# A change to a kernel

A Trainium2 kernel in Tile for eight cores. Each change is traced through the code before it is run; then its result is given, and at the end why.

## The reference

~~~python
import math
import jax, jax.numpy as jnp
from jax import lax
import numpy as np
D_MODEL = 1024
BATCH = 1
SEQ = 1024
DEPTH = 1
MIX_WIDTH = D_MODEL
ATTN_WIDTH = MIX_WIDTH // 2
POOL_WIDTH = MIX_WIDTH - ATTN_WIDTH
N_DIFF_HEADS = 4
DIFF_HEAD_DIM = ATTN_WIDTH // N_DIFF_HEADS // 2
DIFF_V_DIM = 2 * DIFF_HEAD_DIM
POOL_WINDOWS = (2, 4, 8, 16)
N_POOL_GROUPS = len(POOL_WINDOWS)
POOL_GROUP_DIM = POOL_WIDTH // N_POOL_GROUPS
IN_WIDTH = 3 * ATTN_WIDTH + POOL_WIDTH
FF_MULTIPLE = 256
D_FF = ((8 * D_MODEL + 3 * FF_MULTIPLE - 1) // (3 * FF_MULTIPLE)) * FF_MULTIPLE
Q_BLOCK = 128
NORM_EPS = 1e-5
kernel_name = "hymba_diffattn_multiscale_pool_block"
def rms_norm(x, g):
    xf = x.astype(jnp.float32)
    y = xf * lax.rsqrt(jnp.mean(xf * xf, axis=-1, keepdims=True) + NORM_EPS)
    return (y * g.astype(jnp.float32)).astype(x.dtype)
def lambda_init(layer):
    return 0.8 - 0.6 * math.exp(-0.3 * layer)
def diff_attention(q, k, v, lam):
    seq = q.shape[1]
    scale = DIFF_HEAD_DIM ** -0.5
    q1 = jnp.transpose(q[:, :, :, 0, :], (0, 2, 1, 3)) * scale
    q2 = jnp.transpose(q[:, :, :, 1, :], (0, 2, 1, 3)) * scale
    k1 = jnp.transpose(k[:, :, :, 0, :], (0, 2, 1, 3))
    k2 = jnp.transpose(k[:, :, :, 1, :], (0, 2, 1, 3))
    vh = jnp.transpose(v, (0, 2, 1, 3)).astype(jnp.float32)
    outs = []
    for blk in range(seq // Q_BLOCK):
        start = blk * Q_BLOCK
        end = start + Q_BLOCK
        mask = jnp.arange(end)[None, :] <= (start + jnp.arange(Q_BLOCK))[:, None]
        s1 = jnp.einsum('bhqd,bhkd->bhqk', q1[:, :, start:end], k1[:, :, :end]).astype(jnp.float32)
        s2 = jnp.einsum('bhqd,bhkd->bhqk', q2[:, :, start:end], k2[:, :, :end]).astype(jnp.float32)
        s1 = jnp.where(mask, s1, -jnp.inf)
        s2 = jnp.where(mask, s2, -jnp.inf)
        attn = jax.nn.softmax(s1, axis=-1) - lam * jax.nn.softmax(s2, axis=-1)
        outs.append(jnp.einsum('bhqk,bhkv->bhqv', attn, vh[:, :, :end]))
    o = jnp.concatenate(outs, axis=2)
    return jnp.transpose(o, (0, 2, 1, 3)).astype(v.dtype)
def causal_multiscale_pool(u, pool_w, pool_scale):
    seq = u.shape[1]
    pos_count = (jnp.arange(seq) + 1)[None, :, None]
    ys = []
    for g, w in enumerate(POOL_WINDOWS):
        ug = u[..., g * POOL_GROUP_DIM:(g + 1) * POOL_GROUP_DIM].astype(jnp.float32)
        cs = jnp.cumsum(ug, axis=1)
        prev = jnp.pad(cs, ((0, 0), (w, 0), (0, 0)))[:, :seq]
        count = jnp.minimum(pos_count, w).astype(jnp.float32)
        resid = (cs - prev) / count - ug
        ys.append(jnp.einsum('bsc,cd->bsd', resid, pool_w[g].astype(jnp.float32)))
    y = jnp.concatenate(ys, axis=-1) * pool_scale.astype(jnp.float32)
    return y.astype(u.dtype)
def setup_float32(seed: int = 0) -> dict:
    key = jax.random.key(0)
    ks = jax.random.split(key, 14)
    f32 = jnp.float32
    def nrm(k, shape, fan_in):
        return jax.random.normal(k, shape, f32) * (fan_in ** -0.5)
    def gain(k, shape):
        return 1.0 + 0.02 * jax.random.normal(k, shape, f32)
    return {
        "x": jax.random.normal(ks[0], (BATCH, SEQ, D_MODEL), f32),
        "norm1_g": gain(ks[1], (DEPTH, D_MODEL)),
        "w_in": nrm(ks[2], (DEPTH, D_MODEL, IN_WIDTH), D_MODEL),
        "lam_qk": 0.1 * jax.random.normal(ks[3], (DEPTH, 4, DIFF_HEAD_DIM), f32),
        "subln_g": gain(ks[4], (DEPTH, DIFF_V_DIM)),
        "pool_w": nrm(ks[5], (DEPTH, N_POOL_GROUPS, POOL_GROUP_DIM, POOL_GROUP_DIM), POOL_GROUP_DIM),
        "pool_scale": gain(ks[6], (DEPTH, POOL_WIDTH)),
        "w_out": nrm(ks[7], (DEPTH, MIX_WIDTH, D_MODEL), MIX_WIDTH),
        "norm2_g": gain(ks[8], (DEPTH, D_MODEL)),
        "w_gate": nrm(ks[9], (DEPTH, D_MODEL, D_FF), D_MODEL),
        "w_up": nrm(ks[10], (DEPTH, D_MODEL, D_FF), D_MODEL),
        "w_down": nrm(ks[11], (DEPTH, D_FF, D_MODEL), D_FF),
        "final_g": gain(ks[12], (D_MODEL,)),
    }
def reference_float32(x, norm1_g, w_in, lam_qk, subln_g, pool_w, pool_scale, w_out,
              norm2_g, w_gate, w_up, w_down, final_g):
    bsz, seq, _ = x.shape
    for layer in range(DEPTH):
        lam0 = lambda_init(layer)
        h = rms_norm(x, norm1_g[layer])
        proj = jnp.einsum('bsd,de->bse', h, w_in[layer])
        q = proj[..., :ATTN_WIDTH].reshape(bsz, seq, N_DIFF_HEADS, 2, DIFF_HEAD_DIM)
        k = proj[..., ATTN_WIDTH:2 * ATTN_WIDTH].reshape(bsz, seq, N_DIFF_HEADS, 2, DIFF_HEAD_DIM)
        v = proj[..., 2 * ATTN_WIDTH:3 * ATTN_WIDTH].reshape(bsz, seq, N_DIFF_HEADS, DIFF_V_DIM)
        u = proj[..., 3 * ATTN_WIDTH:]
        lq = lam_qk[layer].astype(jnp.float32)
        lam = (jnp.exp(jnp.sum(lq[0] * lq[1])) - jnp.exp(jnp.sum(lq[2] * lq[3])) + lam0)
        a = diff_attention(q, k, v, lam)
        a = (rms_norm(a, subln_g[layer]) * (1.0 - lam0)).reshape(bsz, seq, ATTN_WIDTH)
        p = causal_multiscale_pool(u, pool_w[layer], pool_scale[layer])
        mixed = jnp.concatenate([a, p], axis=-1)
        x = x + jnp.einsum('bse,ed->bsd', mixed, w_out[layer])
        h2 = rms_norm(x, norm2_g[layer])
        gate = jnp.einsum('bsd,df->bsf', h2, w_gate[layer])
        up = jnp.einsum('bsd,df->bsf', h2, w_up[layer])
        x = x + jnp.einsum('bsf,fd->bsd', jax.nn.silu(gate) * up, w_down[layer])
    return rms_norm(x, final_g)
_drawn_inputs = setup_float32
def setup_float32(seed=0):
    import zlib
    import numpy as np
    out = dict(_drawn_inputs(seed))
    spreads = {}
    factors = {'lam_qk': 8.0, 'subln_g': 5.884, 'pool_scale': 5.288, 'norm2_g': 5.004, 'final_g': 2.894}
    for name, (base, spread) in spreads.items():
        noise = np.random.default_rng([zlib.crc32(name.encode()), seed]).standard_normal(out[name].shape)
        drawn = base * np.exp(spread * noise) if base else spread * noise
        out[name] = __import__('jax').numpy.asarray(drawn.astype(out[name].dtype))
    for name, factor in factors.items():
        out[name] = (out[name] * factor).astype(out[name].dtype)
    return out
def setup_inputs():
    return {k: jnp.asarray(v).astype(jnp.bfloat16) for k, v in setup_float32(0).items()}
def reference(**inputs):
    out = reference_float32(**{k: v.astype(jnp.float32) for k, v in inputs.items()})
    return jax.tree.map(lambda v: v.astype(jnp.bfloat16), out)
~~~

## The kernel

This version passes the check below.

~~~python
import numpy as np
import concourse.bass as bass
from concourse import mybir
from concourse.libnrt import PhysicalAddress, get_dma_mask_from_physical, logical_to_physical_core_id
BF = mybir.dt.bfloat16
F32 = mybir.dt.float32
ACT = mybir.ActivationFunctionType
ALU = mybir.AluOpType
POOL = mybir.EngineType.Pool
GROUPS = [list(range(8))]
NT = 8
KD = 8
FT = 11
EPS = 1e-5
LAM0 = 0.8 - 0.6
ARMS = 256
def input_shard_spec():
    return {
        "w_gate": (None, None, "hbm"),
        "w_up": (None, None, "hbm"),
        "w_down": (None, "hbm", None),
    }
def _phys(arm, rank):
    return logical_to_physical_core_id(
        arm.logical - arm.logical % 8 + rank, arm.node_id_4, trn_type="TRN2")
def _route(arm, rank):
    ph = _phys(arm, rank)
    return PhysicalAddress.from_phys(ph), get_dma_mask_from_physical(arm.pa.phys, ph)
def _pair_send(tc, cc, dst, src, sem):
    for arm in tc.SwitchCoreId([POOL], n=ARMS):
        pa, mask = _route(arm, (arm.logical % 8) ^ 1)
        cc.remote_dma(dst, src, remote_sem=sem, pid=pa.pnc, routing_id=pa.rid, dma_engine_mask=mask)
    cc.wait_inc(sem, 16, acquire=[dst])
def _root_send(tc, cc, dst_of, src, sem, whole):
    for arm in tc.SwitchCoreId([POOL], n=ARMS):
        me = arm.logical % 8
        pa, mask = _route(arm, 0)
        cc.remote_dma(dst_of(me), src, remote_sem=sem, pid=pa.pnc, routing_id=pa.rid, dma_engine_mask=mask)
        if me == 0:
            total = sum(
                bin(get_dma_mask_from_physical(_phys(arm, q), arm.pa.phys)).count("1") for q in range(8))
            cc.wait_inc(sem, total, acquire=[whole])
def kernel(tc, ins, outs):
    nc = tc.nc
    out = outs[0]
    pid = nc.partition_id()
    x = ins["x"]
    w_in = ins["w_in"]
    v = nc.vector
    s = nc.scalar
    pe = nc.tensor
    with tc.sbuf_pool(name="sb", bufs=1) as sb, tc.psum_pool(name="ps", bufs=2) as ps, \
            tc.sbuf_pool(name="wk", bufs=2) as wk:
        recvA = sb.tile([128, 8, 128], BF, name="recvA")
        x2g = sb.tile([128, 2, KD, 128], BF, name="x2g")
        r2 = sb.tile([128, 2, 128], F32, name="r2")
        prec = sb.tile([128, 1024], BF, name="prec")
        xall = sb.tile([128, NT, 1024], BF, name="xall")
        fin = xall[:].rearrange("p a f -> p (a f)").rearrange("p (h a f) -> p h a f", h=2, a=8)
        ident = sb.tile([128, 128], BF, name="ident")
        mask = sb.tile([128, 128], BF, name="mask")
        ones = sb.tile([128, 128], BF, name="ones")
        nc.gpsimd.memset(ident[:], 0.0)
        nc.gpsimd.affine_select(out=ident[:], in_=ident[:], compare_op=ALU.not_equal, fill=1.0,
                                base=0, pattern=[[-1, 128]], channel_multiplier=1)
        nc.gpsimd.memset(mask[:], 0.0)
        nc.gpsimd.affine_select(out=mask[:], in_=mask[:], compare_op=ALU.is_ge, fill=-1e30,
                                base=0, pattern=[[-1, 128]], channel_multiplier=1)
        nc.gpsimd.memset(ones[:], 1.0)
        mhalf = sb.tile([128, 128], F32, name="mhalf")
        nc.gpsimd.memset(mhalf[:], -0.5)
        def rsqrt(dst, src, add_eps):
            n = src.shape[-1]
            if add_eps:
                nc.gpsimd.tensor_scalar(out=src, in0=src, scalar1=EPS, scalar2=None, op0=ALU.add)
            nc.gpsimd.tensor_tensor(out=dst, in0=src, in1=mhalf[:, 0:n], op=ALU.pow)
        icnt_np = np.zeros((8, 4, 128), np.float32)
        for c in range(8):
            for g, w in enumerate((2, 4, 8, 16)):
                icnt_np[c, g] = 1.0 / np.minimum(c * 128 + np.arange(128) + 1, w)
        icnt_dram = nc.inline_tensor(icnt_np.reshape(8, 512), name="icnt_table")
        xt = [xall[:, i, :] for i in range(NT)]
        vecs = sb.tile([21, 128], BF, name="vecs")
        wqkv = sb.tile([128, KD, 256], BF, name="wqkv")
        wu_ = sb.tile([128, KD, 512], BF, name="wu_")
        wo = sb.tile([128, 8, 1024], BF, name="wo")
        wg = sb.tile([128, KD, FT * 128], BF, name="wg")
        wup = sb.tile([128, KD, FT * 128], BF, name="wup")
        wd = sb.tile([128, FT, 1024], BF, name="wd")
        pw = sb.tile([128, 4, 128], BF, name="pw")
        lq = sb.tile([128, 4, 64], BF, name="lq")
        icnt = sb.tile([128, 4, 128], F32, name="icnt")
        gf = sb.tile([128, 1024], BF, name="gf")
        q = nc.sync
        q.dma_start(out=xt[0][:], in_=x[0, 0:128, :])
        s.dma_start(out=vecs[0:8, :], in_=ins["norm1_g"][0].rearrange("(a b) -> a b", b=128))
        s.dma_start(out=vecs[8:16, :], in_=ins["norm2_g"][0].rearrange("(a b) -> a b", b=128))
        s.dma_start(out=vecs[16:20, :], in_=ins["pool_scale"][0].rearrange("(a b) -> a b", b=128))
        s.dma_start(out=vecs[20:21, :], in_=ins["subln_g"][0].rearrange("(a b) -> a b", b=128))
        q.dma_start(out=wqkv[:, :, 0:64], in_=w_in[0, :, bass.ds(pid * 64, 64)].rearrange("(k p) c -> p k c", p=128))
        q.dma_start(out=wqkv[:, :, 64:128], in_=w_in[0, :, bass.ds(pid * 64 + 512, 64)].rearrange("(k p) c -> p k c", p=128))
        q.dma_start(out=wqkv[:, :, 128:256], in_=w_in[0, :, bass.ds((pid // 2) * 128 + 1024, 128)].rearrange("(k p) c -> p k c", p=128))
        for i in range(1, NT):
            q.dma_start(out=xt[i][:], in_=x[0, i * 128:(i + 1) * 128, :])
        q.dma_start(out=lq[:], in_=ins["lam_qk"][0].partition_broadcast(128))
        q.dma_start(out=icnt[:], in_=icnt_dram[bass.ds(pid, 1), :].rearrange("o (g t) -> (o g) t", g=4).partition_broadcast(128))
        q.dma_start(out=pw[:], in_=ins["pool_w"][0].rearrange("g c d -> c g d"))
        q.dma_start(out=wu_[:], in_=w_in[0, :, 1536:2048].rearrange("(k p) c -> p k c", p=128))
        for h in range(4):
            q.dma_start(out=wo[:, 2 * h:2 * h + 2, :], in_=ins["w_out"][0, h * 256:(h + 1) * 256, :].rearrange("(k p) c -> p k c", p=128))
        for c0, c1 in ((0, 384), (384, 768), (768, 1152), (1152, 1408)):
            for wt, src in ((wg, ins["w_gate"]), (wup, ins["w_up"])):
                q.dma_start(out=wt[:, :, c0:c1], in_=src[0, :, c0:c1].rearrange("(k p) c -> p k c", p=128))
        for a, b in ((0, 4), (4, 8), (8, 11)):
            q.dma_start(out=wd[:, a:b, :], in_=ins["w_down"][0, a * 128:b * 128, :].rearrange("(k p) c -> p k c", p=128))
        q.dma_start(out=gf[:], in_=ins["final_g"][:].partition_broadcast(128))
        with tc.collective(replica_groups=GROUPS, sems=6,
                           shared_outs=[recvA[:], x2g[:, 1], r2[:, 1], prec[:], xall[:]]) as cc:
            sA, sX, sR, sP, sF0, sF1 = cc.sems
            vt_ps = ps.tile([128, 21], BF, name="vt_ps", tag="tp")
            pe.transpose(vt_ps[:, 0:21], vecs[0:21, :], ident[0:21, 0:21])
            vt = sb.tile([128, 21], F32, name="vt")
            v.tensor_copy(out=vt[:], in_=vt_ps[:])
            sub_g = sb.tile([128, 1], F32, name="sub_g")
            v.tensor_scalar(out=sub_g[:], in0=vt[:, 20:21], scalar1=1.0 - LAM0, scalar2=None, op0=ALU.mult)
            for k in range(KD):
                v.tensor_scalar(out=wqkv[:, k, :], in0=wqkv[:, k, :], scalar1=vt[:, k:k + 1], scalar2=None, op0=ALU.mult)
            xT = sb.tile([128, KD, 16 + 1024], BF, name="xT")
            v.memset(xT[:, :, 0:16], 0.0)
            nat = sb.tile([128, NT, 384], BF, name="nat")
            nc.gpsimd.memset(nat[:, :, 0:256], 0.0)
            qkT = sb.tile([128, 2, 1024], BF, name="qkT")
            ss = sb.tile([128, NT], F32, name="ss")
            rall = sb.tile([128, 1 + NT], F32, name="rall")
            v.memset(rall[:, 0:1], 0.0)
            lsum = sb.tile([128, NT], F32, name="lsum")
            a_in = sb.tile([128, NT, 128], BF, name="a_in")
            lp = sb.tile([128, 2, 64], F32, name="lp")
            ls = sb.tile([128, 2], F32, name="ls")
            le = sb.tile([128, 2], F32, name="le")
            cs8 = sb.tile([128, 8], F32, name="cs8")
            cs = sb.tile([128, 1], F32, name="cs")
            def lam():
                lqv = lq[:].rearrange("p (a b) c -> p a b c", b=2)
                v.tensor_tensor(out=lp[:], in0=lqv[:, :, 0, :], in1=lqv[:, :, 1, :], op=ALU.mult)
                v.tensor_reduce(out=ls[:], in_=lp[:], axis=mybir.AxisListType.X, op=ALU.add)
                s.activation(out=le[:], in_=ls[:], func=ACT.Exp)
                v.memset(cs8[:], 1.0)
                t = sb.tile([128, 1], F32, name="lamt")
                v.tensor_tensor(out=t[:], in0=le[:, 1:2], in1=le[:, 0:1], op=ALU.subtract)
                v.tensor_scalar(out=cs8[:].rearrange("p (a b) -> p a b", b=2)[:, :, 1],
                                in0=cs8[:].rearrange("p (a b) -> p a b", b=2)[:, :, 1],
                                scalar1=t[:, 0:1], scalar2=LAM0, op0=ALU.mult, op1=ALU.subtract)
                v.tensor_copy(out=cs[:], in_=cs8[:, bass.ds(pid, 1)])
            def front(i):
                tok = slice(16 + i * 128, 16 + (i + 1) * 128)
                junk = wk.tile([128, 1024], BF, name="junk")
                if i in (2, 5):
                    v.scalar_tensor_tensor(out=junk[:], in0=xt[i][:], scalar=1.0 / 1024, in1=xt[i][:],
                                           op0=ALU.mult, op1=ALU.mult, accum_out=ss[:, i:i + 1])
                else:
                    s.activation(out=junk[:], in_=xt[i][:], func=ACT.Square, scale=1.0 / 32, accum_out=ss[:, i:i + 1])
                tp = ps.tile([128, KD, 128], BF, name="tp", tag="tp")
                for k in range(KD):
                    pe.transpose(tp[:, k, :], xt[i][:, k * 128:(k + 1) * 128], ident[:])
                v.tensor_copy(out=xT[:, :, tok], in_=tp[:])
                r = rall[:, 1 + i:2 + i]
                rsqrt(r, ss[:, i:i + 1], True)
                pq = ps.tile([128, 256], F32, name="pq", tag="mm")
                for k in range(KD):
                    pe.matmul(pq[:], lhsT=xT[:, k, tok], rhs=wqkv[:, k, :], start=(k == 0), stop=(k == KD - 1))
                s.activation(out=nat[:, i, 0:256].rearrange("p (a b) -> p a b", b=128)[:, :, 0:64],
                             in_=pq[:, 0:128].rearrange("p (a b) -> p a b", b=64), func=ACT.Copy, scale=r)
                s.activation(out=nat[:, i, 256:384], in_=pq[:, 128:256], func=ACT.Copy, scale=r)
                t2 = ps.tile([128, 2, 128], BF, name="t2", tag="tp")
                for a in range(2):
                    pe.transpose(t2[:, a, :], nat[:, i, a * 128:(a + 1) * 128], ident[:])
                v.tensor_copy(out=qkT[:, :, i * 128:(i + 1) * 128], in_=t2[:])
            st = {}
            def scores(i):
                n = (i + 1) * 128
                S = ps.tile([128, 1024], F32, name="S", tag="S")
                for c0 in range(0, n, 512):
                    c1 = min(n, c0 + 512)
                    diag = c1 == n
                    pe.matmul(S[:, c0:c1], lhsT=qkT[:, 0, i * 128:(i + 1) * 128], rhs=qkT[:, 1, c0:c1],
                              start=True, stop=not diag)
                    if diag:
                        pe.matmul(S[:, n - 128:n], lhsT=ident[:], rhs=mask[:], start=False, stop=True)
                nm = wk.tile([128, 1], F32, name="nm")
                v.reduce_max(out=nm[:], in_=S[:, 0:n], axis=mybir.AxisListType.X)
                v.tensor_scalar(out=nm[:], in0=nm[:], scalar1=-0.125, scalar2=None, op0=ALU.mult)
                P = wk.tile([128, 1024], BF, name="P")
                s.activation(out=P[:, 0:n], in_=S[:, 0:n], func=ACT.Exp, bias=nm[:, 0:1], scale=0.125,
                             accum_out=lsum[:, i:i + 1])
                st[i] = P
            def pv(i):
                n = i + 1
                P = st[i]
                tp = ps.tile([128, KD, 128], BF, name="tpP", tag="tp")
                for j in range(n):
                    pe.transpose(tp[:, j, :], P[:, j * 128:(j + 1) * 128], ident[:])
                PT = wk.tile([128, NT, 128], BF, name="PT")
                v.tensor_copy(out=PT[:, 0:n, :], in_=tp[:, 0:n, :])
                o = ps.tile([128, 128], F32, name="o", tag="mm")
                for j in range(n):
                    pe.matmul(o[:], lhsT=PT[:, j, :], rhs=nat[:, j, 256:384], start=(j == 0), stop=(j == n - 1))
                rl = wk.tile([128, 1], F32, name="rl")
                v.reciprocal(out=rl[:], in_=lsum[:, i:i + 1])
                v.tensor_scalar(out=a_in[:, i, :], in0=o[:], scalar1=rl[:, 0:1], scalar2=cs[:, 0:1],
                                op0=ALU.mult, op1=ALU.mult)
            front(0)
            front(1)
            scores(0)
            lam()
            for i in range(2, NT):
                front(i)
                scores(i - 1)
                pv(i - 2)
            scores(7)
            pv(6)
            pv(7)
            inc = cc.remote_dma_broadcast_einops(recvA[:], a_in[:], remote_sem=sA, rearrange="R p S f -> S p R f")
            cc.wait_inc(sA, inc, acquire=[recvA[:]])
            mixT = sb.tile([128, 8, 128], BF, name="mixT")
            xo = sb.tile([128, KD, 144], BF, name="xo")
            v.tensor_copy(out=xo[:], in_=xT[:, :, bass.ds(pid * 128, 144)])
            ro = sb.tile([128, 2], F32, name="ro")
            v.tensor_copy(out=ro[:], in_=rall[:, bass.ds(pid, 2)])
            dg = sb.tile([128, 2, 128], BF, name="dg")
            for a in range(2):
                v.tensor_scalar(out=dg[:, a, :], in0=ident[:], scalar1=ro[:, a:a + 1], scalar2=None, op0=ALU.mult)
            rb_ps = ps.tile([128, 256], F32, name="rb_ps", tag="mm")
            pe.matmul(rb_ps[:], lhsT=ones[:], rhs=dg[:].rearrange("p a b -> p (a b)"), start=True, stop=True)
            rb = sb.tile([128, 144], F32, name="rb")
            s.copy(out=rb[:], in_=rb_ps[:, 112:256])
            for k in range(KD):
                s.activation(out=wu_[:, k, :], in_=wu_[:, k, :], func=ACT.Copy, scale=vt[:, k:k + 1])
            us = sb.tile([128, 4, 144], F32, name="us")
            for hh in range(2):
                up = ps.tile([128, 2, 144], F32, name="up", tag="mm")
                for g in range(2):
                    gg = hh * 2 + g
                    for k in range(KD):
                        pe.matmul(up[:, g, :], lhsT=wu_[:, k, gg * 128:(gg + 1) * 128], rhs=xo[:, k, :],
                                  start=(k == 0), stop=(k == KD - 1))
                for g in range(2):
                    v.tensor_tensor(out=us[:, hh * 2 + g, :], in0=up[:, g, :], in1=rb[:], op=ALU.mult)
            A = [sb.tile([128, 4 - l, 144], F32, name=f"A{l}") for l in range(4)]
            v.tensor_tensor(out=A[0][:, :, 1:144], in0=us[:, :, 1:144], in1=us[:, :, 0:143], op=ALU.add)
            v.tensor_tensor(out=A[1][:, :, 3:144], in0=A[0][:, 1:, 3:144], in1=A[0][:, 1:, 1:142], op=ALU.add)
            v.tensor_tensor(out=A[2][:, :, 7:144], in0=A[1][:, 1:, 7:144], in1=A[1][:, 1:, 3:140], op=ALU.add)
            v.tensor_tensor(out=A[3][:, :, 15:144], in0=A[2][:, 1:, 15:144], in1=A[2][:, 1:, 7:136], op=ALU.add)
            res = sb.tile([128, 4, 128], F32, name="res")
            for g in range(4):
                v.tensor_tensor(out=res[:, g, :], in0=A[g][:, 0, 16:144], in1=icnt[:, g, :], op=ALU.mult)
            resb = sb.tile([128, 4, 128], BF, name="resb")
            v.tensor_tensor(out=resb[:], in0=res[:], in1=us[:, :, 16:144], op=ALU.subtract)
            pp = ps.tile([128, 4, 128], F32, name="pp", tag="mm")
            for g in range(4):
                pe.matmul(pp[:, g, :], lhsT=pw[:, g, :], rhs=resb[:, g, :], start=True, stop=True)
            for g in range(4):
                s.activation(out=mixT[:, 4 + g, :], in_=pp[:, g, :], func=ACT.Copy, scale=vt[:, 16 + g:17 + g])
            ah = sb.tile([128, 4, 128], F32, name="ah")
            rv = recvA[:].rearrange("p (h s) f -> p h s f", s=2)
            v.tensor_tensor(out=ah[:], in0=rv[:, :, 0, :], in1=rv[:, :, 1, :], op=ALU.add)
            ssh = sb.tile([128, 4], F32, name="ssh")
            an = sb.tile([128, 4, 128], BF, name="an")
            for h in range(4):
                junk = wk.tile([128, 128], BF, name="junkh")
                s.activation(out=junk[:], in_=ah[:, h, :], func=ACT.Square, scale=128.0 ** -0.5, accum_out=ssh[:, h:h + 1])
            rsqrt(ssh[:], ssh[:], True)
            for h in range(4):
                v.tensor_scalar(out=an[:, h, :], in0=ah[:, h, :], scalar1=ssh[:, h:h + 1], scalar2=None, op0=ALU.mult)
            at = ps.tile([128, 4, 128], BF, name="at", tag="tp")
            for h in range(4):
                pe.transpose(at[:, h, :], an[:, h, :], ident[:])
            v.tensor_scalar(out=mixT[:, 0:4, :], in0=at[:], scalar1=sub_g[:, 0:1], scalar2=None, op0=ALU.mult)
            x1T = sb.tile([128, KD, 128], BF, name="x1T")
            sq = sb.tile([128, KD, 128], BF, name="sq")
            xps = ps.tile([128, KD, 128], F32, name="xps", tag="S")
            for dt in range(KD):
                for n_, e in enumerate((4, 5, 6, 7, 0, 1, 2, 3)):
                    pe.matmul(xps[:, dt, :], lhsT=wo[:, e, dt * 128:(dt + 1) * 128], rhs=mixT[:, e, :],
                              start=(n_ == 0), stop=(n_ == 7))
                v.tensor_tensor(out=x1T[:, dt, :], in0=xps[:, dt, :], in1=xo[:, dt, 16:144], op=ALU.add)
                v.tensor_scalar(out=x2g[:, 0, dt, :], in0=x1T[:, dt, :], scalar1=vt[:, 8 + dt:9 + dt], scalar2=None, op0=ALU.mult)
                s.activation(out=sq[:, dt, :], in_=x1T[:, dt, :], func=ACT.Square)
            _pair_send(tc, cc, x2g[:, 1], x2g[:, 0], sX)
            s2 = ps.tile([128, 128], F32, name="s2", tag="mm")
            for dt in range(KD):
                pe.matmul(s2[:], lhsT=ones[:], rhs=sq[:, dt, :], start=(dt == 0), stop=(dt == KD - 1))
            m2 = sb.tile([128, 128], F32, name="m2")
            v.tensor_scalar(out=m2[:], in0=s2[:], scalar1=1.0 / 1024, scalar2=EPS, op0=ALU.mult, op1=ALU.add)
            rsqrt(r2[:, 0], m2[:], False)
            _pair_send(tc, cc, r2[:, 1], r2[:, 0], sR)
            actT = sb.tile([128, FT, 2, 128], BF, name="actT")
            for f in range(FT):
                gu = ps.tile([128, 2, 2, 128], F32, name="gu", tag="mm")
                for a, wt in enumerate((wg, wup)):
                    for k in range(KD):
                        pe.matmul(gu[:, a], lhsT=wt[:, k, f * 128:(f + 1) * 128], rhs=x2g[:, :, k, :],
                                  start=(k == 0), stop=(k == KD - 1))
                gs = wk.tile([128, 2, 2, 128], BF, name="gs")
                for a in range(2):
                    v.tensor_tensor(out=gs[:, a], in0=gu[:, a], in1=r2[:], op=ALU.mult)
                sg = wk.tile([128, 2, 128], BF, name="sg")
                s.activation(out=sg[:], in_=gs[:, 0], func=ACT.Silu)
                v.tensor_tensor(out=actT[:, f], in0=sg[:], in1=gs[:, 1], op=ALU.mult)
            dP = ps.tile([128, 1024], F32, name="dP", tag="S")
            psend = sb.tile([128, 1024], BF, name="psend")
            for c in range(2):
                cs_ = slice(c * 512, (c + 1) * 512)
                for f in range(FT):
                    pe.matmul(dP[:, cs_], lhsT=actT[:, f, 1], rhs=wd[:, f, cs_], start=(f == 0), stop=(f == FT - 1))
                v.tensor_copy(out=psend[:, cs_], in_=dP[:, cs_])
            _pair_send(tc, cc, prec[:], psend[:], sP)
            dO = ps.tile([128, 1024], F32, name="dO", tag="S")
            ssf = sb.tile([128, 2], F32, name="ssf")
            rf = sb.tile([128, 1], F32, name="rf")
            for c in range(2):
                cs_ = slice(c * 512, (c + 1) * 512)
                for f in range(FT):
                    pe.matmul(dO[:, cs_], lhsT=actT[:, f, 0], rhs=wd[:, f, cs_], start=(f == 0), stop=False)
                for j in range(4):
                    dt = c * 4 + j
                    pe.matmul(dO[:, dt * 128:(dt + 1) * 128], lhsT=x1T[:, dt, :], rhs=ident[:], start=False, stop=False)
                pe.matmul(dO[:, cs_], lhsT=ident[:], rhs=prec[:, cs_], start=False, stop=True)
                junk = wk.tile([128, 512], BF, name="junkf")
                s.activation(out=junk[:], in_=dO[:, cs_], func=ACT.Square, scale=1.0 / 32, accum_out=ssf[:, c:c + 1])
            v.tensor_tensor(out=rf[:], in0=ssf[:, 0:1], in1=ssf[:, 1:2], op=ALU.add)
            rsqrt(rf[:], rf[:], True)
            fo = sb.tile([128, 2, 512], BF, name="fo")
            for c, sem in ((0, sF0), (1, sF1)):
                cs_ = slice(c * 512, (c + 1) * 512)
                v.scalar_tensor_tensor(out=fo[:, c, :], in0=dO[:, cs_], scalar=rf[:, 0:1], in1=gf[:, cs_],
                                       op0=ALU.mult, op1=ALU.mult)
                _root_send(tc, cc, lambda me, c=c: fin[:, c, me, :], fo[:, c, :], sem, fin[:, c])
                nc.sync.dma_start(out=out[0].rearrange("(a p) f -> p a f", p=128)[:, :, cs_], in_=fin[:, c])
~~~

## The check

Each version is built for the chip and then run in the instruction-level simulator with its race detector on. The run must end, and the outputs must be finite and agree with the reference within bounds. A version can fail by a data race, a semaphore race, a deadlock, NaN or inf, wrong values, a read of memory that it has not written, or a refusal by the build. The simulator fills memory that was never written with NaN and refuses most reads of bytes that still belong to an earlier tile. Tile gives a tile its slot at its first write; tiles of one tag take their slots in the order in which the code first writes them, while other ready work may be reordered; a deadlock over slots is found when the kernel is built.

## Change 1, to the kernel above

~~~diff
--- before.py
+++ after.py
@@ -56,7 +56,19 @@
         r2 = sb.tile([128, 2, 128], F32, name="r2")
         prec = sb.tile([128, 1024], BF, name="prec")
         xall = sb.tile([128, NT, 1024], BF, name="xall")
-        fin = xall[:].rearrange("p a f -> p (a f)").rearrange("p (h a f) -> p h a f", h=2, a=8)
+        fin = sb.tile([128, 2, 8, 512], BF, name="fin")
+        xflat = xall[:].rearrange("p a f -> p (a f)")
+        used = [0]
+        def late(*shape):
+            n = int(np.prod(shape))
+            ap = xflat[:, used[0]:used[0] + n]
+            used[0] += n
+            assert used[0] <= NT * 1024
+            if len(shape) == 2:
+                return ap.rearrange("p (a b) -> p a b", a=shape[0])
+            if len(shape) == 3:
+                return ap.rearrange("p (a b c) -> p a b c", a=shape[0], b=shape[1])
+            return ap
         ident = sb.tile([128, 128], BF, name="ident")
         mask = sb.tile([128, 128], BF, name="mask")
         ones = sb.tile([128, 128], BF, name="ones")
@@ -90,7 +102,8 @@
         pw = sb.tile([128, 4, 128], BF, name="pw")
         lq = sb.tile([128, 4, 64], BF, name="lq")
         icnt = sb.tile([128, 4, 128], F32, name="icnt")
-        gf = sb.tile([128, 1024], BF, name="gf")
+        gf = late(1024)
+        v.memset(fin[:], 0.0)
         q = nc.sync
         q.dma_start(out=xt[0][:], in_=x[0, 0:128, :])
         s.dma_start(out=vecs[0:8, :], in_=ins["norm1_g"][0].rearrange("(a b) -> a b", b=128))
@@ -113,9 +126,9 @@
                 q.dma_start(out=wt[:, :, c0:c1], in_=src[0, :, c0:c1].rearrange("(k p) c -> p k c", p=128))
         for a, b in ((0, 4), (4, 8), (8, 11)):
             q.dma_start(out=wd[:, a:b, :], in_=ins["w_down"][0, a * 128:b * 128, :].rearrange("(k p) c -> p k c", p=128))
-        q.dma_start(out=gf[:], in_=ins["final_g"][:].partition_broadcast(128))
+        q.dma_start(out=gf, in_=ins["final_g"][:].partition_broadcast(128))
         with tc.collective(replica_groups=GROUPS, sems=6,
-                           shared_outs=[recvA[:], x2g[:, 1], r2[:, 1], prec[:], xall[:]]) as cc:
+                           shared_outs=[recvA[:], x2g[:, 1], r2[:, 1], prec[:], fin[:]]) as cc:
             sA, sX, sR, sP, sF0, sF1 = cc.sems
             vt_ps = ps.tile([128, 21], BF, name="vt_ps", tag="tp")
             pe.transpose(vt_ps[:, 0:21], vecs[0:21, :], ident[0:21, 0:21])
@@ -152,8 +165,8 @@
                                 in0=cs8[:].rearrange("p (a b) -> p a b", b=2)[:, :, 1],
                                 scalar1=t[:, 0:1], scalar2=LAM0, op0=ALU.mult, op1=ALU.subtract)
                 v.tensor_copy(out=cs[:], in_=cs8[:, bass.ds(pid, 1)])
-            def front(i):
-                tok = slice(16 + i * 128, 16 + (i + 1) * 128)
+            tps, pqs, Ps, PTs = {}, {}, {}, {}
+            def f_tr(i):
                 junk = wk.tile([128, 1024], BF, name="junk")
                 if i in (2, 5):
                     v.scalar_tensor_tensor(out=junk[:], in0=xt[i][:], scalar=1.0 / 1024, in1=xt[i][:],
@@ -163,20 +176,22 @@
                 tp = ps.tile([128, KD, 128], BF, name="tp", tag="tp")
                 for k in range(KD):
                     pe.transpose(tp[:, k, :], xt[i][:, k * 128:(k + 1) * 128], ident[:])
-                v.tensor_copy(out=xT[:, :, tok], in_=tp[:])
+                v.tensor_copy(out=xT[:, :, 16 + i * 128:16 + (i + 1) * 128], in_=tp[:])
+                rsqrt(rall[:, 1 + i:2 + i], ss[:, i:i + 1], True)
+            def f_proj(i):
+                tok = slice(16 + i * 128, 16 + (i + 1) * 128)
                 r = rall[:, 1 + i:2 + i]
-                rsqrt(r, ss[:, i:i + 1], True)
                 pq = ps.tile([128, 256], F32, name="pq", tag="mm")
                 for k in range(KD):
                     pe.matmul(pq[:], lhsT=xT[:, k, tok], rhs=wqkv[:, k, :], start=(k == 0), stop=(k == KD - 1))
                 s.activation(out=nat[:, i, 0:256].rearrange("p (a b) -> p a b", b=128)[:, :, 0:64],
                              in_=pq[:, 0:128].rearrange("p (a b) -> p a b", b=64), func=ACT.Copy, scale=r)
                 s.activation(out=nat[:, i, 256:384], in_=pq[:, 128:256], func=ACT.Copy, scale=r)
+            def f_qk(i):
                 t2 = ps.tile([128, 2, 128], BF, name="t2", tag="tp")
                 for a in range(2):
                     pe.transpose(t2[:, a, :], nat[:, i, a * 128:(a + 1) * 128], ident[:])
                 v.tensor_copy(out=qkT[:, :, i * 128:(i + 1) * 128], in_=t2[:])
-            st = {}
             def scores(i):
                 n = (i + 1) * 128
                 S = ps.tile([128, 1024], F32, name="S", tag="S")
@@ -193,33 +208,40 @@
                 P = wk.tile([128, 1024], BF, name="P")
                 s.activation(out=P[:, 0:n], in_=S[:, 0:n], func=ACT.Exp, bias=nm[:, 0:1], scale=0.125,
                              accum_out=lsum[:, i:i + 1])
-                st[i] = P
-            def pv(i):
+                Ps[i] = P
+            def pv_t(i):
                 n = i + 1
-                P = st[i]
                 tp = ps.tile([128, KD, 128], BF, name="tpP", tag="tp")
                 for j in range(n):
-                    pe.transpose(tp[:, j, :], P[:, j * 128:(j + 1) * 128], ident[:])
+                    pe.transpose(tp[:, j, :], Ps[i][:, j * 128:(j + 1) * 128], ident[:])
                 PT = wk.tile([128, NT, 128], BF, name="PT")
                 v.tensor_copy(out=PT[:, 0:n, :], in_=tp[:, 0:n, :])
+                PTs[i] = PT
+            def pv_m(i):
+                n = i + 1
                 o = ps.tile([128, 128], F32, name="o", tag="mm")
                 for j in range(n):
-                    pe.matmul(o[:], lhsT=PT[:, j, :], rhs=nat[:, j, 256:384], start=(j == 0), stop=(j == n - 1))
+                    pe.matmul(o[:], lhsT=PTs[i][:, j, :], rhs=nat[:, j, 256:384], start=(j == 0), stop=(j == n - 1))
                 rl = wk.tile([128, 1], F32, name="rl")
                 v.reciprocal(out=rl[:], in_=lsum[:, i:i + 1])
                 v.tensor_scalar(out=a_in[:, i, :], in0=o[:], scalar1=rl[:, 0:1], scalar2=cs[:, 0:1],
                                 op0=ALU.mult, op1=ALU.mult)
-            front(0)
-            front(1)
-            scores(0)
-            lam()
-            for i in range(2, NT):
-                front(i)
-                scores(i - 1)
-                pv(i - 2)
-            scores(7)
-            pv(6)
-            pv(7)
+            f_tr(0)
+            for t in range(NT + 5):
+                if t + 1 < NT:
+                    f_tr(t + 1)
+                if 0 <= t - 2 < NT:
+                    scores(t - 2)
+                if t < NT:
+                    f_proj(t)
+                if 0 <= t - 4 < NT:
+                    pv_m(t - 4)
+                if 0 <= t - 1 < NT:
+                    f_qk(t - 1)
+                if 0 <= t - 3 < NT:
+                    pv_t(t - 3)
+                if t == 2:
+                    lam()
             inc = cc.remote_dma_broadcast_einops(recvA[:], a_in[:], remote_sem=sA, rearrange="R p S f -> S p R f")
             cc.wait_inc(sA, inc, acquire=[recvA[:]])
             mixT = sb.tile([128, 8, 128], BF, name="mixT")
@@ -234,15 +256,16 @@
             pe.matmul(rb_ps[:], lhsT=ones[:], rhs=dg[:].rearrange("p a b -> p (a b)"), start=True, stop=True)
             rb = sb.tile([128, 144], F32, name="rb")
             s.copy(out=rb[:], in_=rb_ps[:, 112:256])
+            xg = sb.tile([128, KD, 144], BF, name="xg")
             for k in range(KD):
-                s.activation(out=wu_[:, k, :], in_=wu_[:, k, :], func=ACT.Copy, scale=vt[:, k:k + 1])
+                v.tensor_scalar(out=xg[:, k, :], in0=xo[:, k, :], scalar1=vt[:, k:k + 1], scalar2=None, op0=ALU.mult)
             us = sb.tile([128, 4, 144], F32, name="us")
             for hh in range(2):
                 up = ps.tile([128, 2, 144], F32, name="up", tag="mm")
                 for g in range(2):
                     gg = hh * 2 + g
                     for k in range(KD):
-                        pe.matmul(up[:, g, :], lhsT=wu_[:, k, gg * 128:(gg + 1) * 128], rhs=xo[:, k, :],
+                        pe.matmul(up[:, g, :], lhsT=wu_[:, k, gg * 128:(gg + 1) * 128], rhs=xg[:, k, :],
                                   start=(k == 0), stop=(k == KD - 1))
                 for g in range(2):
                     v.tensor_tensor(out=us[:, hh * 2 + g, :], in0=up[:, g, :], in1=rb[:], op=ALU.mult)
@@ -254,7 +277,7 @@
             res = sb.tile([128, 4, 128], F32, name="res")
             for g in range(4):
                 v.tensor_tensor(out=res[:, g, :], in0=A[g][:, 0, 16:144], in1=icnt[:, g, :], op=ALU.mult)
-            resb = sb.tile([128, 4, 128], BF, name="resb")
+            resb = late(4, 128)
             v.tensor_tensor(out=resb[:], in0=res[:], in1=us[:, :, 16:144], op=ALU.subtract)
             pp = ps.tile([128, 4, 128], F32, name="pp", tag="mm")
             for g in range(4):
@@ -265,7 +288,7 @@
             rv = recvA[:].rearrange("p (h s) f -> p h s f", s=2)
             v.tensor_tensor(out=ah[:], in0=rv[:, :, 0, :], in1=rv[:, :, 1, :], op=ALU.add)
             ssh = sb.tile([128, 4], F32, name="ssh")
-            an = sb.tile([128, 4, 128], BF, name="an")
+            an = late(4, 128)
             for h in range(4):
                 junk = wk.tile([128, 128], BF, name="junkh")
                 s.activation(out=junk[:], in_=ah[:, h, :], func=ACT.Square, scale=128.0 ** -0.5, accum_out=ssh[:, h:h + 1])
@@ -276,8 +299,8 @@
             for h in range(4):
                 pe.transpose(at[:, h, :], an[:, h, :], ident[:])
             v.tensor_scalar(out=mixT[:, 0:4, :], in0=at[:], scalar1=sub_g[:, 0:1], scalar2=None, op0=ALU.mult)
-            x1T = sb.tile([128, KD, 128], BF, name="x1T")
-            sq = sb.tile([128, KD, 128], BF, name="sq")
+            x1T = late(KD, 128)
+            sq = late(KD, 128)
             xps = ps.tile([128, KD, 128], F32, name="xps", tag="S")
             for dt in range(KD):
                 for n_, e in enumerate((4, 5, 6, 7, 0, 1, 2, 3)):
@@ -294,7 +317,7 @@
             v.tensor_scalar(out=m2[:], in0=s2[:], scalar1=1.0 / 1024, scalar2=EPS, op0=ALU.mult, op1=ALU.add)
             rsqrt(r2[:, 0], m2[:], False)
             _pair_send(tc, cc, r2[:, 1], r2[:, 0], sR)
-            actT = sb.tile([128, FT, 2, 128], BF, name="actT")
+            actT = late(FT, 2, 128)
             for f in range(FT):
                 gu = ps.tile([128, 2, 2, 128], F32, name="gu", tag="mm")
                 for a, wt in enumerate((wg, wup)):
@@ -308,13 +331,13 @@
                 s.activation(out=sg[:], in_=gs[:, 0], func=ACT.Silu)
                 v.tensor_tensor(out=actT[:, f], in0=sg[:], in1=gs[:, 1], op=ALU.mult)
             dP = ps.tile([128, 1024], F32, name="dP", tag="S")
-            psend = sb.tile([128, 1024], BF, name="psend")
+            psend = sq.rearrange("p a b -> p (a b)")
             for c in range(2):
                 cs_ = slice(c * 512, (c + 1) * 512)
                 for f in range(FT):
                     pe.matmul(dP[:, cs_], lhsT=actT[:, f, 1], rhs=wd[:, f, cs_], start=(f == 0), stop=(f == FT - 1))
                 v.tensor_copy(out=psend[:, cs_], in_=dP[:, cs_])
-            _pair_send(tc, cc, prec[:], psend[:], sP)
+            _pair_send(tc, cc, prec[:], psend, sP)
             dO = ps.tile([128, 1024], F32, name="dO", tag="S")
             ssf = sb.tile([128, 2], F32, name="ssf")
             rf = sb.tile([128, 1], F32, name="rf")
@@ -330,7 +353,7 @@
                 s.activation(out=junk[:], in_=dO[:, cs_], func=ACT.Square, scale=1.0 / 32, accum_out=ssf[:, c:c + 1])
             v.tensor_tensor(out=rf[:], in0=ssf[:, 0:1], in1=ssf[:, 1:2], op=ALU.add)
             rsqrt(rf[:], rf[:], True)
-            fo = sb.tile([128, 2, 512], BF, name="fo")
+            fo = late(2, 512)
             for c, sem in ((0, sF0), (1, sF1)):
                 cs_ = slice(c * 512, (c + 1) * 512)
                 v.scalar_tensor_tensor(out=fo[:, c, :], in0=dO[:, cs_], scalar=rf[:, 0:1], in1=gf[:, cs_],
~~~

### Trace

1. Hunks, in order.
- `fin` becomes its own tile [128,2,8,512] BF, 16384 B per partition. `late` hands out slices of `xflat`, a view of `xall`, from element 0 up.
- `gf = late(1024)`; `v.memset(fin[:], 0.0)`.
- The `gf` load targets the slice; `shared_outs` names `fin` in place of `xall`.
- `front` splits into `f_tr`, `f_proj`, `f_qk`; `pv` splits into `pv_t`, `pv_m`; a new loop runs over t. Tags tp, mm, S, P, PT.
- `xg` carries the norm1 gain; `wu_` is no longer scaled.
- `resb`, `an`, `x1T`, `sq`, `actT`, `fo` come from `late`; `psend` is a view of `sq`.

2. Space. The new total is near the limit, so it is added up. The earlier `sb` tiles come to 9216 for the receive buffers, `x2g` and `r2`; 16384 `xall`; 1536 constants and vecs (768 + 512 + 256); weights 4096 + 8192 + 16384 + 67584; 3584 for `pw`, `lq`, `icnt`; 2048 `gf`; 88 `vt` and `sub_g`; 16640 + 6144 + 4096 for `xT`, `nat`, `qkT`; 100 statistics; 2048 `a_in`; 568 for lambda. That is 158708. From `mixT` on: 2048 + 2304 + 1096 + 2304 + 5760 + 2048 + 1024 + 3088 + 4096 + 512 + 5632 + 2048 + 12 + 2048 = 34020. The `wk` pool is 2 × 8968 = 17936. The total is 210664, plus about 376 of padding to 32 B, so 211040.

3. The change adds 16384 (`fin`) + 2304 (`xg`) and removes 2048 + 1024 + 1024 + 2048 + 2048 + 5632 + 2048 + 2048 = 17920. The net is +768, giving about 211808. The Trainium skill's SBUF page leaves about 208 KiB (212992 B) usable on trn2, so this fits with some 1.2 KiB left.

4. Extents of `late`, in elements: `gf` 0–1023, `resb` 1024–1535, `an` 1536–2047, `x1T` 2048–3071, `sq` 3072–4095, `actT` 4096–6911, `fo` 6912–7935. The assertion's bound is 8192, so it holds. Two-dimensional and three-dimensional shapes are rearranged correctly.

5. Who uses those bytes earlier? `xt = [xall[:, i, :] for i in range(NT)]`, so `xt[0]` is elements 0–1023, exactly the range of `gf`. The order in the code is:
- `q.dma_start(out=xt[0][:], in_=x[0, 0:128, :])` writes the first 128 tokens.
- The weight loads follow, then `q.dma_start(out=gf, in_=ins["final_g"][:].partition_broadcast(128))` writes the same 2048 B of every partition.
- Only inside the collective does `f_tr(0)` read `xt[0]`: `s.activation(out=junk[:], in_=xt[0][:], func=ACT.Square, ...)` and eight `pe.transpose(tp[:, k, :], xt[i][:, k * 128:(k + 1) * 128], ident[:])`.

6. Could the read nevertheless come before the second write? Dependencies are tracked through the access history in the order the code is traced: the `gf` load is a write after the `xt[0]` write, and the reads of `f_tr(0)` follow both. The transposes must therefore wait for the `gf` load. Nothing reads `xt[0]` before it, and nothing reloads it after. This is ordered, so it is no race: the ordering itself delivers the wrong bytes. `f_tr(0)` sees 128 identical rows of `final_g`.

7. Consequence. `xT[:, :, 16:144]` and `rall[:, 1]` are built from `final_g`. Keys and values of tokens 0–127 are then identical across the block, and later queries attend to them. On the core with `pid` 0, `xo` reads `xT[:, :, 0:144]` and its residual `xo[:, dt, 16:144]` is `final_g` instead of x. Core 1's pooling halo of 16 columns is also wrong. The values stay finite: `final_g` has magnitude near 2.9, so its mean square is positive. The output rows 0–127 lose their true residual entirely, far outside any rounding bound.

8. The other `late` slices. `resb` overlays the first half of `xt[1]`; its write comes in code after all `f_tr` calls, and those reads order it. `x1T` and `sq` overlay `xt[2]` and `xt[3]`, `actT` `xt[4]` to part of `xt[6]`, `fo` the rest of `xt[6]` and part of `xt[7]`; all are first written after `f_tr(7)`, each under a name written before its read. `psend` over `sq` is written after the `s2` matmuls that read `sq`, in code order. These overlays are sound; only `gf` is written too early.

9. The pipeline. At t=0: `f_tr(1)`, `f_proj(0)`. At t=1: `f_tr(2)`, `f_proj(1)`, `f_qk(0)`. At t=2: `f_tr(3)`, `scores(0)`, `f_proj(2)`, `f_qk(1)`, `lam()`. `scores(0)` needs `qkT` of tile 0, written at t=1. At t=4: `f_tr(5)`, `scores(2)`, `f_proj(4)`, `pv_m(0)`, `f_qk(3)`, `pv_t(1)`; `cs` exists from t=2 and `PTs[0]` from t=3. At t=11 `pv_m(7)` closes; t=12 is empty.

10. Slots. With two P slots, `scores(2)` at t=4 reuses P0, whose last reader `pv_t(0)` stands at t=3. `PT` of tile 0 is read by `pv_m(0)` at t=4, before `pv_t(1)` writes the next. Each tp and mm tile is written and drained within its own function, so no cycle forms. Banks: tp 2, mm 2, S 4, which makes 8.

11. `xg`: VectorE multiplies `xo`, in SBUF, by the per-partition scalar `vt[:, k:k+1]`. The contraction index k·128+p carries the gain, so moving it from `wu_` to the other operand is algebraically equal; one bf16 rounding moves. `fin[:, c, me, :]` is [128,512], matching `fo[:, c, :]`, and the memset covers bytes a non-root core would output unwritten.

12. Weighing. The build fits and the schedule has no slot cycle. The `gf` load over `xt[0]` takes effect on every schedule, is ordered, and produces finite values. The run should end and the comparison should fail, with tokens 0–127 grossly off and later ones disturbed through attention.

Verdict before the run: it gives wrong values (chance of passing: 3 in 100).

### Result

The version gave wrong values.

~~~text
AssertionError: relative error 9.999800e-01 > 2e-2
assert 0.9999799829723425 < 0.02
~~~

## Trying a fix

Steps 5 to 7 found it: the `gf` load replaces `xt[0]` before `f_tr(0)` reads it, so relative error 9.999800e-01 exceeds 2e-2. A separate 2048 B tile would exceed step 3's 212992 B, so the load moves behind the loop's reads. The other `late` slices are written later already.

~~~diff
--- before.py
+++ after.py
@@ -127,5 +127,4 @@
         for a, b in ((0, 4), (4, 8), (8, 11)):
             q.dma_start(out=wd[:, a:b, :], in_=ins["w_down"][0, a * 128:b * 128, :].rearrange("(k p) c -> p k c", p=128))
-        q.dma_start(out=gf, in_=ins["final_g"][:].partition_broadcast(128))
         with tc.collective(replica_groups=GROUPS, sems=6,
                            shared_outs=[recvA[:], x2g[:, 1], r2[:, 1], prec[:], fin[:]]) as cc:
@@ -243,4 +242,5 @@
                 if t == 2:
                     lam()
+            q.dma_start(out=gf, in_=ins["final_g"][:].partition_broadcast(128))
             inc = cc.remote_dma_broadcast_einops(recvA[:], a_in[:], remote_sem=sA, rearrange="R p S f -> S p R f")
             cc.wait_inc(sA, inc, acquire=[recvA[:]])
~~~

The square and the eight transposes of `f_tr(0)` now precede the load in code, so the load waits for them and `xt[0]` holds x when read. `gf` is next read when `fo` is formed, which waits for the load. No byte, slot or semaphore total of the kernel changes. The remaining risk is a second numerical fault hidden under the large error, such as the moved rounding of `xg`; that looks small. Chance of passing: 93 in 100.

The patched version passed the check.

The pass confirms that the late load cures the wrong values; the patched version was not run on a chip. All overlays, the pipelined loop and `xg` stay, and nothing of the change is given up. The load now waits for the readers of `xt[0]`, an order its bytes need. The code shows no other slice written too early. That a separate tile would not fit rests on step 3's sum; no run tried it.

## Why change 1 failed

The order of writes and reads in the code decides what a shared range holds. The fault comes from `late`, which starts at element 0 of `xflat`, while an early load fills its first slice. In the first kernel `gf` was its own tile, and that protected `xt[0]`.

A chip would be harmed too, since the same ordered writes put `final_g` where x belongs.

The trace in hindsight. The forecast was right, and steps 5 and 6 decided it. Recounted: 210664 B before padding, 376 B of padding, +768 B net, 211808 B in all; slices end at element 7935; the pipeline closes with `pv_m(7)` at t=11; PSUM uses 8 banks. The patched version keeps the other `late` overlays, the `psend` view of `sq`, the pipelined loop and `xg`, so its pass settles in the simulator the doubts weighed in steps 3 and 8 to 11. The message gives one number whose metric is not printed, so it does not show how far the rows after 127 were off.

To carry over. When a tile is replaced by a slice of a buffer that is dead only later, compare the place of its first write in the code, early loads included, with the last read of the old contents; ordering by the framework keeps that mistake silent and gives wrong values.
